# A change to a kernel

A Trainium2 kernel in Tile. Each change is traced through the code before it is run; then its result is given, and at the end why.

## The inputs

From the reference program:

~~~python
D_MODEL = 1024
BATCH = 1
SEQ = 512
DEPTH = 1
EPS = 1e-6
D_FF = 2816
MLA_HEADS = 8
MLA_Q_RANK = 384
MLA_KV_RANK = 256
MLA_NOPE = 64
MLA_ROPE = 32
MLA_V = 64
MLA_THETA = 10000.0
MLA_WIDTH = MLA_HEADS * MLA_V
DIL_HEADS = 8
DIL_HEAD_DIM = 64
DIL_PATTERNS = ((128, 1), (512, 4), (2048, 16))
DIL_WIDTH = DIL_HEADS * DIL_HEAD_DIM
ROPE_THETA = 500000.0
ROPE_DIM = DIL_HEAD_DIM // 4
N_BRANCH = 2
Q_BLOCK = 128
NEG = -1e30
IN_SPLITS = (MLA_Q_RANK, MLA_KV_RANK, MLA_ROPE, DIL_WIDTH, DIL_WIDTH, DIL_WIDTH, N_BRANCH * D_MODEL)
IN_DIM = int(sum(IN_SPLITS))
DEPTH_2 = 2
CHUNK = 64
N_MIXERS = 2
N_LAYERS_A = (DEPTH_2 + N_MIXERS - 1) // N_MIXERS
N_LAYERS_B = DEPTH_2 // N_MIXERS
CONV_A_WIDTH = 31
CONV_B_WIDTH = 3
N_GROUPS = 4
EXPERTS_PER_GROUP = 8
N_EXPERTS = N_GROUPS * EXPERTS_PER_GROUP
TOP_K = 2
D_EXPERT = D_MODEL // 2
ROUTE_BLOCK = 128
ALPHA = (2.0 * DEPTH_2) ** 0.25
BETA = (8.0 * DEPTH_2) ** -0.25
LN_EPS = 1e-5
_drawn_inputs = setup_inputs
def setup_inputs(seed=0):
    out = dict(first_inputs(seed))
    for name, value in second_inputs(seed + 1).items():
        if name != "x":
            out[name + "_2"] = value
    return out
def setup_inputs(seed=0):
    import zlib
    import numpy as np
    out = dict(_drawn_inputs(seed))
    spreads = {}
    factors = {'a_b_in_2': 8.0,
     'a_b_dw_2': 8.0,
     'a_ln_g_2': 8.0,
     'a_ln_b_2': 8.0,
     'a_b_out_2': 4.026,
     'ffn_ln_g_2': 2.944,
     'ffn_ln_b_2': 3.198,
     'r_b_group_2': 4.534,
     'r_b_expert_2': 5.727}
    for name, (base, spread) in spreads.items():
        noise = np.random.default_rng([zlib.crc32(name.encode()), seed]).standard_normal(out[name].shape)
        drawn = base * np.exp(spread * noise) if base else spread * noise
        out[name] = __import__('jax').numpy.asarray(drawn.astype(out[name].dtype))
    for name, factor in factors.items():
        out[name] = (out[name] * factor).astype(out[name].dtype)
    return out
~~~

## The kernel

This version passes the check below. Parts that the changes do not touch are left out, as marked.

~~~python
import math
from contextlib import ExitStack
import numpy as np
import concourse.bass as bass
import concourse.tile as tile
from concourse import mybir
from concourse.bass import ds
from concourse._compat import with_exitstack
F32 = mybir.dt.float32
F32R = mybir.dt.float32r
BF = mybir.dt.bfloat16
I32 = mybir.dt.int32
# ... lines 13 to 16 left out
P = 128
T = 512
D = 1024
DC = 8
DFF = 2816
EPS = 1e-6
# ... lines 23 to 25 left out
NSLAB = 22
# ... lines 27 to 42 left out
def layout(inp):
    r = {}
    def tiles(w, order=None, width=256):
# ... lines 46 to 52 left out
    taps = np.zeros((32, D), np.float32)
    taps[:31] = inp["a_w_dw_2"][0]
    taps = taps.reshape(8, 4, 8, 4, 32).transpose(1, 4, 2, 0, 3).reshape(P, 256)
# ... lines 56 to 77 left out
    r["a_in"], r["a_out"] = tiles(inp["a_w_in_2"][0]), tiles(inp["a_w_out_2"][0])
# ... lines 79 to 153 left out
    def job(self, fn, alloc=(), free=(), blocks=(), pieces=(), splits=None):
        self.jobs.append(dict(fn=fn, alloc=list(alloc), free=list(free), blocks=list(blocks), pieces=list(pieces)))
        return len(self.jobs) - 1
# ... lines 157 to 160 left out
        for j, job in enumerate(self.jobs):
# ... lines 162 to 170 left out
        for job in self.jobs:
# ... lines 172 to 174 left out
        for j, job in enumerate(self.jobs):
# ... lines 176 to 207 left out
def body(ctx, tc, A, out, stop=99, dbg=None):
    nc = tc.nc
    vec, act, pe, pool, sp = nc.vector, nc.scalar, nc.tensor, nc.gpsimd, nc.sync
    drv = Drv(NSLAB)
    S = {}
    cp = ctx.enter_context(tc.tile_pool(name="cp", bufs=1))
    slab = ctx.enter_context(tc.tile_pool(name="slab", bufs=NSLAB))
    wk = ctx.enter_context(tc.tile_pool(name="wk", bufs=9))
    sm = ctx.enter_context(tc.tile_pool(name="sm", bufs=16))
    mmp = ctx.enter_context(tc.tile_pool(name="mmp", bufs=6, space=PSUM))
# ... lines 218 to 222 left out
    def w_(dt=F32, shape=(P, T)):
        return wk.tile(list(shape), dt, name=nm("w"), tag="w")
    def s_(n=16, dt=F32):
        return sm.tile([P, n], dt, name=nm("s"), tag="s")
    def mm_():
        return mmp.tile([P, T], F32, name=nm("mm"), tag="mm")
    def ax_():
        return axp.tile([P, T], F32, name=nm("ax"), tag="ax")
# ... lines 231 to 233 left out
        S[name] = slab.tile(list(shape), dt, name=nm(name), tag="slab")
# ... lines 235 to 250 left out
    def piece(name, src, kc, ncols=256):
        return dict(name=name, src=src, n=kc * ncols, pat="p (k n) -> p k n", dim=dict(k=kc))
    def blk(p, kc, c0, fn=None):
        return dict(piece=p, kc=kc, c0=c0, fn=fn)
    def run():
        print("slab peak without loads", drv.plan()[0])
        for job in drv.jobs:
# ... lines 258 to 266 left out
    def gemm(blocks, xh, xl, psums, mid=None):
# ... lines 268 to 282 left out
    onesf = cp.tile([P, P], F32, name="onesf")
# ... lines 284 to 292 left out
    def col(name, j):
        o = VOFF[name] + j
        return cols[:, o : o + 1]
    def mod(l, j, one=False):
        return (mods1 if one else mods)[:, l, j : j + 1]
    LNS = (("mix_ln_g_2", "mix_ln_b_2", 0, 0, 24), ("ffn_ln_g_2", "ffn_ln_b_2", 0, 1, 0), ("mix_ln_g_2", "mix_ln_b_2", 1, 1, 24))
    def mod_cols():
        flush()
        vec.tensor_tensor(gb, mods1[:, 0, 16:24], cols[:, VOFF["a_b_out_2"] : VOFF["a_b_out_2"] + 8], ALU.mult)
        for i, (g, b, l, lm, base) in enumerate(LNS):
            gc = cols[:, VOFF[g] + 8 * l : VOFF[g] + 8 * l + 8]
            bc = cols[:, VOFF[b] + 8 * l : VOFF[b] + 8 * l + 8]
            sc, sh = mods1[:, lm, base + 8 : base + 16], mods[:, lm, base : base + 8]
# ... lines 306 to 310 left out
        for l in range(2):
# ... lines 312 to 319 left out
            for c in range(DC):
                pe.matmul(ps[:, 64:100], onesf, rwt[:, l, c, :], start=(c == 0), stop=(c == DC - 1))
# ... lines 322 to 325 left out
    rwt = cp.tile([P, 2, DC, 36], F32, name="rwt")
# ... lines 327 to 333 left out
    def moe_consts():
# ... lines 335 to 342 left out
        act.dma_start(rows2, bass.AP(tensor=rw.tensor, offset=rw.offset + 2 * T, ap=[[0, P], [1, P]]))
        vec.tensor_copy(trib, tri)
        vec.memset(onesb, 1.0)
        pt = ax_()
        pe.transpose(pt[:, 0:P], rows2, ident)
# ... lines 348 to 385 stand in the diff
        return q
    def H(c):
        return S[f"h{c // 4}"][:, c % 4, :]
    def XH(c):
        return S[f"xh{c // 4}"][:, c % 4, :]
    def XL(c):
        return S[f"xl{c // 4}"][:, c % 4, :]
    SH4 = (P, 4, T)
    XAL = [(f"{a}{i}", SH4, F32R) for a in ("xh", "xl") for i in (0, 1)]
    XFR = [a[0] for a in XAL]
    def prep_rms(c, g, sq):
        x = H(c)
# ... lines 398 to 408 stand in the diff
        act.dma_start(cols, A["cols"])
        xv = A["xT"].rearrange("(c p) t -> p c t", p=P)
        for i in range(4):
            sp.dma_start(S[f"h{i // 2}"][:, 2 * (i % 2) : 2 * (i % 2) + 2, :], xv[:, 2 * i : 2 * i + 2, :])
        act.dma_start(cst, A["cst"])
        vec.memset(onesf, 1.0)
        vec.memset(mhalf, -0.5)
        act.activation(cact, cols[:, VOFF["c_2"] : VOFF["c_2"] + 8], AF.Silu)
        for i, n in enumerate(("ffn1_post_g", "ffn2_post_g")):
            vec.tensor_scalar(hpost[:, 8 * i : 8 * i + 8], cols[:, VOFF[n] : VOFF[n] + 8], 0.5, None, op0=ALU.mult)
    drv.job(start, alloc=[("h0", SH4, F32), ("h1", SH4, F32)])
    late_ = []
    def flush():
        todo = late_[:]
        late_.clear()
        for f in todo:
            f()
    def ada_side(l, j, p):
        acc = w_()[:, :256]
        for k in range(DC):
# ... lines 429 to 460 left out
        vec.tensor_scalar(kk, kk, M, M, op0=ALU.add, op1=ALU.subtract)
        for cc in (C1, C2, C3):
            vec.scalar_tensor_tensor(a, kk, -cc, a, op0=ALU.mult, op1=ALU.add)
        vec.tensor_scalar(a, a, tabc(i, 1), PI_LO, op0=ALU.add, op1=ALU.min)
# ... lines 465 to 482 left out
    def ffn(tag, wg, wu, wd):
# ... lines 484 to 493 left out
        def gu_job(cs):
            bl = []
            for c in cs:
                bl += [blk(gp[c // 2], DC, (c % 2) * P), blk(up[c // 2], DC, (c % 2) * P)]
            al = []
            for c in cs:
                n, o = hid_name(c)
                if o == 0:
                    al.append((n, (P, 2, 2, T), F32R))
            pc, side, al2 = take_side()
            def fn():
                ps = [mm_() for _ in bl]
                gemm(bl, XH, XL, ps)
                flush()
                R = st["R"]
                for i, c in enumerate(cs):
                    g = w_()
                    vec.tensor_tensor(g, ps[2 * i], R, ALU.mult)
                    s = w_()
                    act.activation(s, g, AF.Silu)
                    u = w_()
                    vec.tensor_tensor(u, ps[2 * i + 1], R, ALU.mult)
                    hd = w_()
                    vec.tensor_tensor(hd, u, s, ALU.mult)
                    act.activation(HID(c, 0), hd, AF.Copy)
                    vec.tensor_tensor(HID(c, 1), hd, f32(HID(c, 0)), ALU.subtract)
                if side:
                    side()
            fr = XFR if cs[-1] == 21 else []
            drv.job(fn, alloc=al + al2, free=fr, blocks=bl, pieces=pc)
        def d_jobs(q):
# ... lines 525 to 553 stand in the diff
        gu_job([0, 1])
        for c in range(2, 6):
            gu_job([c])
        for q in range(4):
            if q < 3:
                a, b = qs[q + 1]
                gu_job([a])
                d_jobs(q)
                for c in range(a + 1, b):
                    gu_job([c])
            else:
# ... lines 565 to 583 stand in the diff
                prep_rms(c, col(gname, c), st["sq"])
        return nxt
    def dump(name):
        if dbg and name in dbg:
            def fn():
                for c in range(DC):
                    sp.dma_start(dbg[name][c * P : (c + 1) * P, :], H(c))
            drv.job(fn)
    def dump2(name, sl, n=4):
        if dbg and name in dbg:
            def fn():
                for c in range(n):
                    a = S[sl][:, c, :]
                    sp.dma_start(dbg[name][c * P : (c + 1) * P, :], a.bitcast(F32) if a.dtype != F32 else a)
            drv.job(fn)
    n1 = rms_next("ffn1_pre_g")
    def first_prep():
        for c in range(DC):
            n1(c)
        n1(None)
    drv.job(first_prep, alloc=XAL)
# ... lines 605 to 615 left out
    def tblk(arr, j, kc=DC, width=256):
        per = width // P
        p = shared((arr, j // per), lambda: piece(f"{arr}{j // per}", A[arr][j // per], kc, width))
        return blk(p, kc, (j % per) * P)
    def gjob(bl, xh, xl, evac, alloc=(), free=(), mid=False):
        def fn():
            ps = [mm_() for _ in bl]
            gemm(bl, xh, xl, ps, flush if mid else None)
            flush()
            for i, p_ in enumerate(ps):
                evac(i, p_)
        drv.job(fn, alloc=alloc, free=free, blocks=bl)
    def proj(js, evac, alloc=(), free=()):
        gjob([tblk("w_in", j) for j in js], XH, XL, evac, alloc, free)
    def to_tok(src, dst, j):
        pt = ax_()
        for t in range(4):
            pe.transpose(pt[:, t * P : (t + 1) * P], src[:, t * P : (t + 1) * P], ident)
        act.activation(dst[:, :, j * P : (j + 1) * P], pt.rearrange("p (t f) -> p t f", t=4), AF.Copy)
    def ev_low(n, c, ps):
        t = S[n][:, c, :]
        vec.tensor_tensor(t, ps, st["R"], ALU.mult)
        if c == 0:
            st[n] = Sum()
        st[n].add(square(t))
    def CQ(c, i):
        return S[f"cqs{c // 2}"][:, c % 2, i, :]
    def CK(c, i):
# ... lines 644 to 650 stand in the diff
                for c in range(nch):
                    t = w_()
                    vec.scalar_tensor_tensor(t, S[src][:, c, :], col(g, c), R, op0=ALU.mult, op1=ALU.mult)
                    act.activation(dst(c, 0), t, AF.Copy)
                    vec.tensor_tensor(dst(c, 1), t, f32(dst(c, 0)), ALU.subtract)
        late_.append(apply)
    proj([0, 1, 2, 3], lambda i, ps: ev_low(*(("cqr", i) if i < 3 else ("ckr", 0)), ps),
         alloc=[("cqr", SH4, F32), ("ckr", SH4, F32)])
    def ev_kr(i, ps):
        if i == 0:
            ev_low("ckr", 1, ps)
            late_.append(low_stats)
        else:
            t = w_()
            vec.tensor_tensor(t, S["tab"][:, 1 + i, :], st["R"], ALU.mult)
# ... lines 666 to 672 left out
    def ev_d(name, j0, sc):
        def ev(i, ps):
            q0 = w_()
            vec.scalar_tensor_tensor(q0, ps, sc, st["R"], op0=ALU.mult, op1=ALU.mult)
# ... lines 677 to 688 left out
            vec.tensor_tensor(t, ps, st["R"], ALU.mult)
# ... lines 690 to 746 left out
    def turn(i):
        for kc in range(4):
            pt = ax_()
# ... lines 750 to 756 left out
        vn, on = ("vd", "ob") if i < 8 else ("va", "oa")
# ... lines 758 to 768 left out
    drv.job(ld_mask, alloc=[("mask", SH4, F32)])
    for i in range(17):
        al, fr = [], []
# ... lines 772 to 786 left out
        def fn(i=i):
            if i < 16:
                scores(i)
            if i:
                turn(i - 1)
                if i % 2 == 0:
                    values(i - 1)
            if i >= 13:
                for c in (2 * (i - 13), 2 * (i - 13) + 1):
                    prep_rms(c, col("mix_pre_g", c), None)
        drv.job(fn, alloc=al, free=fr)
    dump2("oah", "oah")
    dump2("obh", "obh")
    YAL = [(f"{a}{i}", SH4, F32R) for a in ("yh", "yl") for i in (0, 1)]
# ... lines 801 to 808 left out
    for c in range(DC):
        def ev_g(i, ps, c=c):
            t = w_()
            vec.tensor_tensor(t, ps, st["R"], ALU.mult)
            act.activation(t, t, AF.Sigmoid, bias=col("b_gate", 8 * i + c))
            st[f"gm{i}"] = t
        gjob([tblk("w_in", 20 + c), tblk("w_in", 28 + c)], XH, XL, ev_g, alloc=YAL if c == 0 else [],
             free=XFR if c == 7 else [])
        bl = [tblk("w_ba", c, 4, 512), tblk("w_bb", c, 4, 512)]
        def fn1(c=c, bl=bl):
            ps = [mm_() for _ in range(2)]
            m = [st["gm0"], st["gm1"]]
            for i, o in enumerate(("oa", "ob")):
                gemm(bl[i : i + 1], lambda k: S[o + "h"][:, k, :], lambda k: S[o + "l"][:, k, :], ps[i : i + 1])
# ... lines 823 to 826 left out
        drv.job(fn1, blocks=bl, free=["oah", "oal", "obh", "obl"] if c == 7 else [])
    def simple_out(arr, xh, xl, evac, frees, alloc):
        for a, b in ((0, 4), (4, 6), (6, 8)):
            gjob([tblk(arr, j) for j in range(a, b)], xh, xl, lambda i, ps, a=a: evac(a + i, ps),
                 alloc=alloc if a == 0 else [], free=frees if b == 8 else [], mid=True)
    def ev_mix(c, ps):
        f = S[f"mf{c // 4}"][:, c % 4, :]
# ... lines 834 to 840 stand in the diff
    if stop <= 2:
        run()
        return
    drv.job(moe_consts)
    ffn("r", A["ffn2_g"], A["ffn2_u"], A["ffn2_d"])
    while sides:
        pc, side, al = take_side()
        drv.job(side, pieces=pc, alloc=al)
    def ada_next(c):
        if c is not None:
# ... lines 851 to 855 left out
        return
    class Stat:
        def __init__(self, on_pe=False):
            self.on_pe = on_pe
# ... lines 860 to 896 stand in the diff
            vec.tensor_scalar(m, m, 0.0, LN_EPS, op0=ALU.max, op1=ALU.add)
            r = s_(8)
            pool.tensor_tensor(r[:, 0:4], m, mhalf, op=ALU.pow)
# ... lines 900 to 911 stand in the diff
    def conv_a():
        def U(s, g):
            return S[f"ua{s}"][:, 1024:1564] if g == 0 else S[f"ub{s}"][:, 540 * (g - 1) : 540 * g]
        def W(s):
# ... lines 916 to 920 left out
        drv.job(zero, alloc=[(n, (P, w), F32) for n, w in (("ua0", 1564), ("ub0", 1620), ("ua1", 1564), ("ub1", 1620))])
        def taps(c):
            o = CWOFF + 32 * c
            pool.tensor_tensor(W(c % 2), eye32.rearrange("p (o m) -> p o m", o=1).to_broadcast([P, 32, 32]),
                               cols[:, o : o + 32].rearrange("p (i o) -> p i o", o=1).to_broadcast([P, 32, 32]), op=ALU.mult)
        def conv(c):
            s = c % 2
            ps = mm_()
            for j in range(8):
                for g in range(4):
                    pe.matmul(ps[32 * g : 32 * g + 32, :], W(s)[:, 4 * j + g, :], U(s, g)[:, 4 * j : 4 * j + T],
                              start=(j == 0), stop=(j == 7))
            o = CV(c)
            b = col("a_b_dw_2", c)
            if c == 0:
                st["ln"] = Stat()
                act.activation(o, ps, AF.Identity, bias=b)
                def first():
                    st["ln"].shift(o)
                    vec.tensor_tensor(o, o, st["ln"].sh, ALU.subtract)
                    st["ln"].add(o)
                late_.append(first)
# ... lines 943 to 976 stand in the diff
            L.rows()
            for c in range(DC):
                z = L.apply(c, CV(c))
                act.activation(z, z, AF.Silu, bias=col("a_ln_b_2", c), scale=col("a_ln_g_2", c))
                to_y(c, z)
        drv.job(ln, alloc=YAL, free=["cv0", "cv1"])
    NAT = [(f"nat{i}", (P, 2, D), F32) for i in range(2)]
    def ev_res(l):
        def nat(t):
            return S[f"nat{t // 2}"][:, t % 2, :]
        def turn_rows(hf):
            for t in range(4):
                pt = mm_()
                for c in range(4):
                    pe.transpose(pt[:, c * P : (c + 1) * P], H(4 * hf + c)[:, t * P : (t + 1) * P], ident)
                if hf:
                    st[f"nt{t}"] = pt
                else:
                    act.activation(nat(t)[:, 0:T], pt, AF.Copy)
        def router(c):
            for t in range(4):
                pe.matmul(st["pl"][:, t * 36 : (t + 1) * 36], H(c)[:, t * P : (t + 1) * P], rwt[:, l, c, :],
                          start=(c == 0 and t == 0), stop=(c == DC - 1), skip_group_check=True)
        def ev(c, ps):
            vec.scalar_tensor_tensor(H(c), ps, mod(l, 16 + c, True), H(c), op0=ALU.mult, op1=ALU.add)
            if c == 0:
                L = st["ln"] = Stat()
# ... lines 1004 to 1027 left out
    def rows_out(l):
        r = st["ln"].r
        for t in range(4):
            sc, b = r[:, t : t + 1], r[:, 4 + t : 5 + t]
# ... lines 1032 to 1035 left out
    def conv_b():
        for c in range(DC):
            bl = [tblk("b_in", 8 * i + c) for i in range(3)]
            def fn(c=c, bl=bl):
                ps = [mm_() for _ in bl]
                gemm(bl, XH, XL, ps)
                g = w_()
                act.activation(g, ps[1], AF.Copy)
                up = slab.tile([P, 2 + T], F32, name=nm("up"), tag="slab")
                vec.memset(up[:, 0:2], 0.0)
                vec.tensor_tensor(up[:, 2:], ps[2], g, ALU.mult)
                o = w_()
                vec.tensor_scalar(o, up[:, 0:T], col("b_w_dw_2", c), None, op0=ALU.mult)
                for j in (1, 2):
                    vec.scalar_tensor_tensor(o, up[:, j : j + T], col("b_w_dw_2", 8 * j + c), o, op0=ALU.mult, op1=ALU.add)
                vec.tensor_tensor(o, ps[0], o, ALU.mult)
                to_y(c, o)
            al = YAL + [("up_", SH4, F32), ("up2_", SH4, F32)] if c == 0 else []
# ... lines 1054 to 1061 left out
    def route(l, pl):
# ... lines 1063 to 1065 left out
        L = lg[:, 0:144].rearrange("p (t n) -> p t n", t=4)
# ... lines 1067 to 1081 left out
        vec.tensor_reduce(gm, G, axis=AX.X, op=ALU.max)
# ... lines 1083 to 1087 left out
        vec.tensor_scalar(w4, w4b, 0.0, BIGI, op0=ALU.is_lt, op1=ALU.mult)
# ... lines 1089 to 1091 left out
        vec.tensor_reduce(gi, W4, axis=AX.X, op=ALU.min)
        vec.tensor_tensor(W4, i4, b3(gi, 4), ALU.not_equal)
        vec.tensor_scalar(w4, w4, NEG, None, op0=ALU.mult)
        W4x = w4.rearrange("p (t n o) -> p t n o", t=4, o=1).to_broadcast([P, 4, 4, 8])
        vec.tensor_tensor(W1.rearrange("p t (g e) -> p t g e", g=4), E.rearrange("p t (g e) -> p t g e", g=4), W4x, ALU.add)
        m1, m2, e1 = s_(4), s_(4), s_(4)
# ... lines 1098 to 1127 left out
        def row(i):
            pb = ax_()
# ... lines 1130 to 1138 left out
        def rest():
            c2 = cnt.rearrange("p (a b) -> p a b", b=2)
            fl = s_(16)
            vec.tensor_tensor(fl.rearrange("p (a o) -> p a o", o=1), c2[:, :, 0:1], c2[:, :, 1:2], ALU.max)
            fi = s_(16, I32)
            vec.tensor_scalar(fi, fl, 64.0, None, op0=ALU.is_gt)
            rb["flag"] = fi
            d, e, q = s_(4), s_(4), s_(4)
            act.activation(w4c, w4b, AF.Exp)
            vec.tensor_tensor(d, m2, m1, ALU.subtract)
            act.activation(e, d, AF.Exp)
            vec.tensor_reduce(gs, w4c.rearrange("p (t n) -> p t n", t=4), axis=AX.X, op=ALU.add)
            vec.tensor_scalar(q, e, 1.0, None, op0=ALU.add)
            vec.tensor_tensor(q, q, gs, ALU.mult)
            vec.reciprocal(cw[:, 8:12], q)
            vec.tensor_tensor(cw[:, 12:16], cw[:, 8:12], e, ALU.mult)
            row(2)
            row(3)
        return rest
    def slot_index(sc):
        rw = S["rowsl"]
        wc = s_(4)
        ix = s_(1, I32)
        j1 = w_()
        for i in range(2):
# ... lines 1164 to 1172 stand in the diff
                                     accum_out=wc[:, i : i + 1])
        vec.tensor_tensor(wc[:, 2:3], wc[:, 0:1], wc[:, 1:2], ALU.add)
        return wc[:, 2:3]
    def slot_onehot(sc, pt):
        rw = S["rowsl"]
        vec.tensor_scalar(pt, rw[:, 0, :], sc, None, op0=ALU.is_equal)
        vec.scalar_tensor_tensor(pt, rw[:, 1, :], sc, f32(pt), op0=ALU.is_equal, op1=ALU.add)
    def fetch(l, ix, xx):
        pool.indirect_dma_start(out=xx[:, 0, :], out_offset=None, in_=hrow[l][:, :],
                                in_offset=bass.IndirectOffsetOnAxis(ap=ix[:, :1], axis=0))
    def to_xe(l, xx):
        for h in range(2):
            pt = ax_()
            for k in range(4):
                o = (4 * h + k) * P
                pe.transpose(pt[:, k * P : (k + 1) * P], xx[:, 0, o : o + P], ident)
            for k in range(4):
                c = 4 * h + k
                o, i = xx[:, 1, c * P : (c + 1) * P], pt[:, k * P : (k + 1) * P]
                if h:
                    vec.tensor_scalar(o, i, lnc(2 * l, 0, c), lnc(2 * l, 1, c), op0=ALU.mult, op1=ALU.add)
                else:
                    act.activation(o, i, AF.Identity, bias=lnc(2 * l, 1, c), scale=lnc(2 * l, 0, c))
    def gate_up(half, xe, wts, pg, pu):
        for k4 in range(4):
            k = 4 * half + k4
            for ps, w in ((pg, wts[0:2]), (pu, wts[2:4])):
                for s in range(2):
                    o = k * P + 64 * s
                    pe.matmul(ps[64 * s : 64 * s + 64, :], xe[:, 1, o : o + 64], w[s][:, k4, :],
                              start=(k == 0), stop=(k == DC - 1))
    def hidden_a(pg, pu):
        s = w_()
        act.activation(s, pg, AF.Silu)
# ... lines 1207 to 1209 left out
    def hidden_b(hd, ht):
        pt = ax_()
        for k in range(4):
            pe.transpose(pt[:, k * P : (k + 1) * P], hd[:, k * P : (k + 1) * P], ident)
        act.activation(ht, pt, AF.Copy)
    def down(half, ht, wts, pd):
        for k2 in range(2):
            k = 2 * half + k2
            for n in range(2):
                for s in range(2):
                    pe.matmul(pd[n][64 * s : 64 * s + 64, :], ht[:, k * P + 64 * s : k * P + 64 * s + 64],
                              wts[s][:, k2, n * T : (n + 1) * T], start=(k == 0), stop=(k == 3))
    def weigh(pd, wc, ye):
        for n in range(2):
# ... lines 1224 to 1234 stand in the diff
    def whole_a(l, sc, xx, wg, wu, ht):
        fetch(l, slot_index(sc), xx)
        to_xe(l, xx)
        pg, pu = mm_(), mm_()
# ... lines 1239 to 1253 stand in the diff
            return dict(name=nme, src=src, n=2048, pat="p (k n) -> p k n", dim=dict(k=kc))
        def pieces(e):
            return ([epiece(f"g{l}_{e}_{h}", eg[e][h], 4) for h in range(2)],
                    [epiece(f"u{l}_{e}_{h}", eu[e][h], 4) for h in range(2)],
                    [epiece(f"d{l}_{e}_{h}", ed[e][h], 2) for h in range(2)])
        def prep():
            st["ln"].end()
            flush()
            st["rest"] = route(l, st["pl"])
        def residual():
            L, i = st["ln"], 2 * l
            L.rows()
            for c in range(DC):
                z = L.apply(c, H(c))
                act.activation(H(c), z, AF.Identity, bias=lnc(i, 3, c), scale=lnc(i, 2, c))
        NPAIR = 16
        ET = mybir.EngineType
        ENG = (ET.PE, ET.Activation, ET.DVE, ET.Pool)
        drv.job(prep, alloc=[("rowsl", SH4, F32)], free=["nat0", "nat1"])
        XX = [(f"xx{l}_{i}", HNAT, F32) for i in range(2)]
        XV = [(f"xv{l}", HNAT, F32)]
        YE = [(f"ye{l}_{i}", HNAT, F32R) for i in range(2)]
        cur = [dict() for _ in range(NPAIR)]
        ex = [(pieces(2 * p), pieces(2 * p + 1)) for p in range(NPAIR)]
        def more(c, engines=ENG[:3]):
            for arm in tc.Switch({e: c["v"] for e in engines}, 2):
                if arm == 1:
                    yield
        def ahead(p):
            if p >= NPAIR:
                return
            c = cur[p]
            c["sc"], c["sc2"] = s_(1), s_(1)
            vec.tensor_scalar(c["sc"], pcol[:, 0:1], float(2 * p * T), None, op0=ALU.add)
            vec.tensor_scalar(c["sc2"], pcol[:, 0:1], float(2 * p * T + 64), None, op0=ALU.add)
            fetch(l, slot_index(c["sc"]), S[f"xx{l}_{p % 2}"])
        def ahead2(p):
            if p >= NPAIR:
                return
            c = cur[p]
            c["v"] = nc.values_load(rb["flag"][0:1, p : p + 1], engines=ENG, min_val=0, max_val=1)
            for _ in more(c, (ET.DVE, ET.Pool)):
                fetch(l, slot_index(c["sc2"]), S[f"xv{l}"])
# ... lines 1297 to 1302 stand in the diff
        MAXB = 8
        tab = {}
        def rest_table():
            cnt = rb["cnt"]
            eid, base, cum, nb = s_(MAXB), s_(MAXB), s_(32), s_(32)
            eidi, nbi = s_(MAXB, I32), s_(1, I32)
            tab.update(eidi=eidi, nbi=nbi, base=base)
# ... lines 1310 to 1312 left out
            vec.tensor_tensor_scan(cum, onesf[:, 0:32], nb, 0.0, op0=ALU.mult, op1=ALU.add)
            tmp = s_(32)
            exs = s_(32)
            vec.tensor_tensor(exs, cum, nb, ALU.subtract)
            for i in range(MAXB):
# ... lines 1318 to 1320 left out
                vec.tensor_reduce(base[:, i : i + 1], tmp, axis=AX.X, op=ALU.max)
            vec.tensor_scalar(eid, eid, 31.0, None, op0=ALU.min)
            it = rows[:, 128 : 128 + MAXB]
            vec.tensor_tensor(base, it, base, ALU.subtract)
            vec.tensor_scalar(base, base, 128.0, 128.0, op0=ALU.mult, op1=ALU.add)
            vec.scalar_tensor_tensor(base, eid, 512.0, base, op0=ALU.mult, op1=ALU.add)
            vec.tensor_copy(eidi, eid)
            vec.tensor_copy(nbi, cum[:, 31:32])
        def rest():
            nblk = nc.values_load(tab["nbi"][0:1, 0:1], min_val=0, max_val=MAXB)
            with tc.For_i(0, nblk) as i:
                e = sp.value_load(tab["eidi"][0:1, ds(i, 1)], min_val=0, max_val=31)
                wt = {}
                for nme, src, kc in (("g", eg, 4), ("u", eu, 4), ("d", ed, 2)):
                    for h in range(2):
                        t = slab.tile([P, 2048], F32, name=nm("lw"), tag="slab")
                        v = t.rearrange("p (k n) -> p k n", k=kc)
                        sp.dma_start(v, src[ds(e, 1)].rearrange("a h p k n -> h p (a k) n")[h])
                        wt[nme, h] = v
                bs = s_(1)
# ... lines 1341 to 1350 stand in the diff
        for p in range(NPAIR):
            pA, pB = ex[p]
            c = cur[p]
            def gu_w(h, pA=pA, pB=pB):
                return [pA[0][h]["t"], pB[0][h]["t"], pA[1][h]["t"], pB[1][h]["t"]]
# ... lines 1356 to 1361 stand in the diff
                    gate_up(0, S[f"xv{l}"], gu_w(0), c["pg2"], c["pu2"])
                c["wc"] = slot_weight(c["sc"])
# ... lines 1364 to 1378 stand in the diff
            def f2(p=p, pA=pA, pB=pB, c=c):
                c["pd"] = [mm_(), mm_()]
                down(0, c["ht"], [pA[2][0]["t"], pB[2][0]["t"]], c["pd"])
                if p + 1 < NPAIR:
                    to_xe(l, S[f"xx{l}_{(p + 1) % 2}"])
# ... lines 1384 to 1409 stand in the diff
            L.end()
            L.rows()
            for c in range(DC):
                z = L.apply(c, H(c))
                if last:
                    o = w_()
                    act.activation(o, z, AF.Identity, bias=col("ffn_ln_b_2", 8 + c), scale=col("ffn_ln_g_2", 8 + c))
                    sp.dma_start(out[c * P : (c + 1) * P, :], o)
                else:
                    t = w_()
                    vec.tensor_scalar(t, z, lnc(1, 0, c), lnc(1, 1, c), op0=ALU.mult, op1=ALU.add)
                    act.activation(XH(c), t, AF.Copy)
                    vec.tensor_tensor(XL(c), t, f32(XH(c)), ALU.subtract)
                    act.activation(H(c), z, AF.Identity, bias=lnc(1, 3, c), scale=lnc(1, 2, c))
        drv.job(ffn_ln, alloc=[] if last else XAL)
# ... lines 1425 to 1459 left out
~~~

## The check

Each version is built for the chip and then run in the instruction-level simulator with its race detector on. The run must end, and the outputs must be finite and agree with the reference within bounds. A version can fail by a data race, a semaphore race, a deadlock, NaN or inf, wrong values, a read of memory that it has not written, or a refusal by the build. The simulator fills memory that was never written with NaN and refuses most reads of bytes that still belong to an earlier tile. Tile gives a tile its slot at its first write; tiles of one tag take their slots in the order in which the code first writes them, while other ready work may be reordered; a deadlock over slots is found when the kernel is built.

## Change 1, to the kernel above

~~~diff
--- before.py
+++ after.py
@@ -348,38 +348,51 @@
         vec.tensor_copy(pcol[:, 0:1], pt[:, 0:1])
         pe.transpose(pt[:, P : 2 * P], rows[:, 128:256], ident)
         vec.tensor_copy(pcol[:, 1:2], pt[:, P : P + 1])
-    def token_cols(ssum):
-        ps = ax_()
-        for t in range(4):
-            pe.matmul(ps[:, t : t + 1], ssum[:, t * P : (t + 1) * P], onesf[:, 0:1], start=True, stop=True)
-        return ps[:, 0:4]
-    def bcast(c4):
+    def token_cols(sums, ps=None):
+        ps, begun = (ps, True) if ps is not None else (ax_(), False)
+        parts = [x.parts() for x in sums]
+        for j in range(2):
+            for i, p in enumerate(parts):
+                if j < len(p):
+                    for t in range(4):
+                        pe.matmul(ps[:, 4 * i + t : 4 * i + t + 1], p[j][:, t * P : (t + 1) * P], onesf[:, 0:1],
+                                  start=not begun, stop=(j == len(p) - 1), skip_group_check=True)
+                        begun = True
+        return ps[:, 0 : 4 * len(sums)]
+    def bcast(c4, copy=True):
         pb = ax_()
         for t in range(4):
             pe.transpose(pb[:, t * P : (t + 1) * P], c4[:, t : t + 1].to_broadcast([P, P]), ident)
+        if not copy:
+            return pb
         r = w_()
         act.activation(r, pb, AF.Copy)
         return r
-    def rstd_cols(ssum, n, eps):
-        ps = token_cols(ssum)
+    def rstd_cols(sums, n, eps):
+        ps = token_cols([sums])
         v = s_(4)
         vec.tensor_scalar(v, ps, 1.0 / n, eps, op0=ALU.mult, op1=ALU.add)
         r = s_(4)
         pool.tensor_tensor(r, v, mhalf, op=ALU.pow)
         return r
-    def rstd(ssum, n, eps):
-        return bcast(rstd_cols(ssum, n, eps))
+    def rstd(sums, n, eps, copy=True):
+        return bcast(rstd_cols(sums, n, eps), copy)
     class Sum:
         def __init__(self, eng=None):
             self.t = None
             self.eng = eng or vec
-        def add(self, x):
+            self.last = None
+        def add(self, x, final=False):
             if self.t is None:
                 self.t = x
+            elif final:
+                self.last = x
             else:
                 n = w_()
                 self.eng.tensor_tensor(n, self.t, x, op=ALU.add)
                 self.t = n
+        def parts(self):
+            return [x for x in (self.t, self.last) if x is not None]
     def square(x):
         q = w_()
         act.activation(q, x, AF.Square)
@@ -398,11 +411,12 @@
         act.activation(XH(c), x, AF.Copy, scale=g)
         vec.scalar_tensor_tensor(XL(c), x, g, f32(XH(c)), op0=ALU.mult, op1=ALU.subtract)
         if sq is not None:
-            sq.add(square(x))
+            sq.add(square(x), c == DC - 1)
     def prep_ada(c, l, base):
         t = w_()
-        vec.tensor_scalar(t, H(c), mod(l, base + 8 + c, True), mod(l, base + c), op0=ALU.mult, op1=ALU.add)
-        act.activation(XH(c), t, AF.Copy)
+        sc, sh = mod(l, base + 8 + c, True), mod(l, base + c)
+        act.activation(XH(c), H(c), AF.Identity, bias=sh, scale=sc)
+        act.activation(t, H(c), AF.Identity, bias=sh, scale=sc)
         vec.tensor_tensor(XL(c), t, f32(XH(c)), ALU.subtract)
     st = {}
     def start():
@@ -525,29 +539,32 @@
             a, b = qs[q]
             kq = b - a
             jobs = []
-            for n2 in range(4):
-                p = piece(f"{tag}d{q}_{n2}", wd[n2, :, a:b, :], kq)
-                bl = [blk(p, kq, 0), blk(p, kq, P)]
-                al = [(f"{tag}f{n2 // 2}", SH4, F32)] if q == 0 and n2 % 2 == 0 else []
+            for ns in ([(0,), (1,), (2,), (3,)] if q < 3 else [(0, 1), (2,), (3,)]):
+                bl, al = [], []
+                for n2 in ns:
+                    p = piece(f"{tag}d{q}_{n2}", wd[n2, :, a:b, :], kq)
+                    bl += [blk(p, kq, 0), blk(p, kq, P)]
+                    if q == 0 and n2 % 2 == 0:
+                        al.append((f"{tag}f{n2 // 2}", SH4, F32))
                 pc, side, al2 = take_side()
-                def fn(q=q, n2=n2, bl=bl, side=side, a=a):
+                def fn(q=q, n0=ns[0], bl=bl, side=side, a=a):
                     ps = [mm_() for _ in bl]
                     gemm(bl, lambda k: HID(a + k, 0), lambda k: HID(a + k, 1), ps)
                     flush()
-                    for i in range(2):
-                        c = 2 * n2 + i
+                    for i, p_ in enumerate(ps):
+                        c = 2 * n0 + i
                         f = S[f"{tag}f{c // 4}"][:, c % 4, :]
                         if q == 0:
-                            act.activation(f, ps[i], AF.Copy)
+                            act.activation(f, p_, AF.Copy)
                         else:
-                            vec.tensor_tensor(f, ps[i], f, ALU.add)
+                            vec.tensor_tensor(f, p_, f, ALU.add)
                         if q == 3:
                             if c == 0:
                                 st["fsq"] = Sum(vec)
-                            st["fsq"].add(square(f))
+                            st["fsq"].add(square(f), c == DC - 1)
                     if side:
                         side()
-                fr = [f"{tag}hid{q}_{i}" for i in range((kq + 1) // 2)] if n2 == 3 else []
+                fr = [f"{tag}hid{q}_{i}" for i in range((kq + 1) // 2)] if ns[-1] == 3 else []
                 jobs.append((fn, al + al2, fr, bl, pc))
             for fn, al, fr, bl, pc in jobs:
                 drv.job(fn, alloc=al, free=fr, blocks=bl, pieces=pc)
@@ -565,19 +582,19 @@
                 d_jobs(q)
     def post_rms(tag, gcol, nxt, frees=(), alloc=()):
         def fn():
-            R = rstd(st["fsq"].t, D, EPS)
+            R = rstd(st["fsq"], D, EPS, False)
             for c in range(DC):
                 f = S[f"{tag}f{c // 4}"][:, c % 4, :]
                 t = w_()
                 vec.scalar_tensor_tensor(t, f, gcol(c), R, op0=ALU.mult, op1=ALU.mult)
-                vec.tensor_tensor(H(c), H(c), t, ALU.add)
+                (pool if c % 2 else vec).tensor_tensor(H(c), H(c), t, op=ALU.add)
                 nxt(c)
             nxt(None)
         drv.job(fn, alloc=list(alloc), free=[f"{tag}f0", f"{tag}f1"] + list(frees))
     def rms_next(gname):
         def nxt(c):
             if c is None:
-                st["R"] = rstd(st["sq"].t, D, EPS)
+                st["R"] = rstd(st["sq"], D, EPS)
             else:
                 if c == 0:
                     st["sq"] = Sum(pool)
@@ -644,7 +661,7 @@
         return S["cks"][:, c, i, :]
     LOW = (("cqr", 384, 3, "q_norm_g", CQ), ("ckr", 256, 2, "kv_norm_g", CK))
     def low_stats():
-        rs = [rstd_cols(st[src].t, n, EPS) for src, n, _, _, _ in LOW]
+        rs = [rstd_cols(st[src], n, EPS) for src, n, _, _, _ in LOW]
         def apply():
             for (src, n, nch, g, dst), r in zip(LOW, rs):
                 R = bcast(r)
@@ -834,7 +851,7 @@
         act.activation(f, ps, AF.Copy)
         if c == 0:
             st["fsq"] = Sum()
-        st["fsq"].add(square(f))
+        st["fsq"].add(square(f), c == DC - 1)
     simple_out("w_out", YH, YL, ev_mix, YFR, [("mf0", SH4, F32), ("mf1", SH4, F32)])
     post_rms("m", lambda c: col("mix_post_g", c), rms_next("ffn2_pre_g"), alloc=XAL)
     dump("h2")
@@ -860,37 +877,27 @@
             self.s, self.q = Sum(pool), Sum(pool if on_pe else vec)
             self.ps = ax_() if on_pe else None
             self.n = 0
-            self.last = (None, None)
         def shift(self, y0):
             pb = ax_()
             pe.matmul(pb, onesf, y0, start=True, stop=True)
             self.sh = w_()
             act.activation(self.sh, pb, AF.Copy, scale=1.0 / P)
         def add(self, y, final=False):
-            if final:
-                self.last = (y, square(y))
-                return
             if self.on_pe:
                 for t in range(4):
                     pe.matmul(self.ps[:, t : t + 1], y[:, t * P : (t + 1) * P], onesf[:, 0:1],
                               start=(self.n == 0 and t == 0), stop=(self.n == DC - 1), skip_group_check=True)
             else:
-                self.s.add(y)
-            self.q.add(square(y))
+                self.s.add(y, final)
+            self.q.add(square(y), final)
             self.n += 1
         def end(self):
-            ps = self.ps or ax_()
-            parts = [[x for x in (a.t, b) if x is not None] for a, b in zip((self.s, self.q), self.last)]
-            begun = self.on_pe
-            for j in range(2):
-                for i in range(2):
-                    if j < len(parts[i]):
-                        for t in range(4):
-                            pe.matmul(ps[:, 4 * i + t : 4 * i + t + 1], parts[i][j][:, t * P : (t + 1) * P], onesf[:, 0:1],
-                                      start=not begun, stop=(j == len(parts[i]) - 1), skip_group_check=True)
-                            begun = True
+            ps = token_cols([self.s, self.q], self.ps) if not self.on_pe else None
+            if self.on_pe:
+                ps = self.ps[:, 0:8]
+                token_cols([self.q], self.ps[:, 4:8])
             v = s_(8)
-            vec.tensor_scalar(v, ps[:, 0:8], 1.0 / D, None, op0=ALU.mult)
+            vec.tensor_scalar(v, ps, 1.0 / D, None, op0=ALU.mult)
             m = s_(4)
             vec.tensor_tensor(m, v[:, 0:4], v[:, 0:4], ALU.mult)
             vec.tensor_tensor(m, v[:, 4:8], m, ALU.subtract)
@@ -900,12 +907,15 @@
             vec.scalar_tensor_tensor(r[:, 4:8], v[:, 0:4], -1.0, r[:, 0:4], op0=ALU.mult, op1=ALU.mult)
             self.r = r
         def rows(self):
-            self.R = bcast(self.r[:, 0:4])
-            self.N = bcast(self.r[:, 4:8])
+            self.p = [bcast(self.r[:, 4 * i : 4 * i + 4], False) for i in range(2)]
+            self.R, self.N = w_(), w_()
+            for x, p in zip((self.R, self.N), self.p):
+                act.activation(x, p, AF.Copy)
         def apply(self, c, y):
             z = w_()
-            vec.tensor_tensor(z, y, self.R, ALU.mult)
-            (pool if c % 2 else vec).tensor_tensor(z, z, self.N, op=ALU.add)
+            R, N = self.p if c == 0 else (self.R, self.N)
+            vec.tensor_tensor(z, y, R, ALU.mult)
+            (pool if c % 2 else vec).tensor_tensor(z, z, N, op=ALU.add)
             return z
     def CV(c):
         return S[f"cv{c // 4}"][:, c % 4, :]
@@ -943,34 +953,39 @@
             else:
                 vec.scalar_tensor_tensor(o, ps, b, st["ln"].sh, op0=ALU.add, op1=ALU.subtract)
                 st["ln"].add(o, c == DC - 1)
-        for c in range(DC + 1):
-            bl = [tblk("a_in", c), tblk("a_in", 8 + c)] if c < DC else []
-            def fn(c=c, bl=bl):
-                if c < DC:
-                    ps = [mm_() for _ in bl]
+        def gate(c, pa, pg):
+            s = c % 2
+            sg, u = w_(), w_()
+            act.activation(sg, pg, AF.Sigmoid, bias=col("a_b_in_2", 8 + c))
+            vec.scalar_tensor_tensor(u, pa, col("a_b_in_2", c), sg, op0=ALU.add, op1=ALU.mult)
+            taps(c)
+            for g in range(4):
+                for k in range(4):
+                    n = min(T, 510 + k)
+                    d = U(s, g)[32 * k : 32 * k + 32, 30 - k : 30 - k + n]
+                    x = u[32 * g : 32 * g + 32, 0:n]
+                    if (4 * g + k) % 8 < 5:
+                        vec.tensor_copy(d, x)
+                    else:
+                        act.activation(d, x, AF.Copy)
+        for cs, before, after in [((0, 1), (), ()), ((2,), (0,), (1,))] + [((c,), (), (c - 1,)) for c in range(3, 8)] + [((), (), (7,))]:
+            bl = [b for c in cs for b in (tblk("a_in", c), tblk("a_in", 8 + c))]
+            def fn(cs=cs, before=before, after=after, bl=bl):
+                ps = [mm_() for _ in bl]
+                if bl:
                     gemm(bl, XH, XL, ps)
                 flush()
-                if c < DC:
-                    s = c % 2
-                    sg, u = w_(), w_()
-                    act.activation(sg, ps[1], AF.Sigmoid, bias=col("a_b_in_2", 8 + c))
-                    vec.scalar_tensor_tensor(u, ps[0], col("a_b_in_2", c), sg, op0=ALU.add, op1=ALU.mult)
-                    taps(c)
-                    for g in range(4):
-                        for k in range(4):
-                            n = min(T, 510 + k)
-                            d = U(s, g)[32 * k : 32 * k + 32, 30 - k : 30 - k + n]
-                            x = u[32 * g : 32 * g + 32, 0:n]
-                            if (4 * g + k) % 8 < 5:
-                                vec.tensor_copy(d, x)
-                            else:
-                                act.activation(d, x, AF.Copy)
-                if c:
-                    conv(c - 1)
-                if c < DC:
+                for c in before:
+                    conv(c)
+                flush()
+                for i, c in enumerate(cs):
+                    gate(c, ps[2 * i], ps[2 * i + 1])
+                for c in after:
+                    conv(c)
+                for c in cs:
                     vec.tensor_scalar(H(c), H(c), ALPHA, gb[:, c : c + 1], op0=ALU.mult, op1=ALU.add)
-            drv.job(fn, blocks=bl, alloc=[("cv0", SH4, F32), ("cv1", SH4, F32)] if c == 0 else [],
-                    free=XFR if c == 7 else (["ua0", "ub0", "ua1", "ub1"] if c == 8 else []))
+            drv.job(fn, blocks=bl, alloc=[("cv0", SH4, F32), ("cv1", SH4, F32)] if 0 in cs else [],
+                    free=XFR if 7 in cs else (["ua0", "ub0", "ua1", "ub1"] if 7 in after else []))
         def ln():
             L = st["ln"]
             L.end()
@@ -1164,9 +1179,9 @@
             vec.scalar_tensor_tensor(j1, rw[:, i, :], sc, tokr, op0=ALU.is_equal, op1=ALU.mult, accum_out=wc[:, i : i + 1])
         vec.tensor_tensor(ix, wc[:, 0:1], wc[:, 1:2], ALU.add)
         return ix
-    def slot_weight(sc):
+    def slot_weight(sc, wc=None):
         rw = S["rowsl"]
-        wc = s_(4)
+        wc = s_(4) if wc is None else wc
         j1 = w_()
         for i in range(2):
             vec.scalar_tensor_tensor(j1, rw[:, i, :], sc, rw[:, 2 + i, :], op0=ALU.is_equal, op1=ALU.mult,
@@ -1224,11 +1239,12 @@
             a = slice(n * T, (n + 1) * T)
             act.activation(ye[:, 0, a], pd[n], AF.Copy, scale=wc)
             vec.scalar_tensor_tensor(ye[:, 1, a], pd[n], wc, f32(ye[:, 0, a]), op0=ALU.mult, op1=ALU.subtract)
-    def combine(l, ptile, ye, each=None):
+    def combine(l, terms, each=None):
         for c in range(DC):
             py = mm_()
-            for i in range(2):
-                pe.matmul(py, ye[:, i, c * P : (c + 1) * P], ptile, start=(i == 0), stop=(i == 1))
+            for n, (pt, ye) in enumerate(terms):
+                for i in range(2):
+                    pe.matmul(py, ye[:, i, c * P : (c + 1) * P], pt, start=(n == i == 0), stop=(i == 1 and n == len(terms) - 1))
             vec.scalar_tensor_tensor(H(c), py, mod(l, 40 + c, True), H(c), op0=ALU.mult, op1=ALU.add)
             if each:
                 each(c)
@@ -1239,15 +1255,14 @@
         for h in range(2):
             gate_up(h, xx, wg[h] + wu[h], pg, pu)
         hidden_b(hidden_a(pg, pu), ht)
-    def whole_b(l, sc, ye, wd, ht):
+    def whole_b(l, sc, ye, wd, ht, pt):
         wc = slot_weight(sc)
-        pt = w_(F32R)
         slot_onehot(sc, pt)
         pd = [mm_(), mm_()]
         for h in range(2):
             down(h, ht, wd[h], pd)
         weigh(pd, wc, ye)
-        combine(l, pt, ye)
+        combine(l, [(pt, ye)])
     def moe(l, last):
         eg, eu, ed = A["e_w_gate_2"][l], A["e_w_up_2"][l], A["e_w_down_2"][l]
         def epiece(nme, src, kc):
@@ -1297,6 +1312,7 @@
         def begin():
             ahead(0)
             ahead(1)
+            fix.update(ht=w_(), ht2=w_(), pt=w_(F32R), pt2=w_(F32R))
             st["rest"]()
             ahead2(0)
             to_xe(l, S[f"xx{l}_0"])
@@ -1341,10 +1357,24 @@
                 vec.tensor_copy(bs, tab["base"][:, ds(i, 1)])
                 sc = s_(1)
                 vec.tensor_tensor(sc, pcol[:, 1:2], bs, ALU.add)
-                ht = w_()
-                whole_a(l, sc, S[f"xx{l}_0"], [[wt["g", h]] * 2 for h in range(2)], [[wt["u", h]] * 2 for h in range(2)], ht)
-                whole_b(l, sc, S[f"ye{l}_0"], [[wt["d", h]] * 2 for h in range(2)], ht)
+                whole_a(l, sc, S[f"xx{l}_0"], [[wt["g", h]] * 2 for h in range(2)], [[wt["u", h]] * 2 for h in range(2)], fix["ht"])
+                whole_b(l, sc, S[f"ye{l}_0"], [[wt["d", h]] * 2 for h in range(2)], fix["ht"], fix["pt"])
         LW = [(f"lw{l}{i}_", (P, 2048), F32) for i in range(6)]
+        fix = {}
+        def close(p):
+            c = cur[p]
+            main = (c["pt"], S[f"ye{l}_{p % 2}"])
+            over = (c["pt2"], S[f"ye{l}_{(p + 1) % 2}"])
+            for arm in tc.Switch({e: c["v"] for e in ENG[:3]}, 2):
+                if arm == 0:
+                    if p < NPAIR - 1:
+                        combine(l, [main])
+                else:
+                    pd = [mm_(), mm_()]
+                    for h in range(2):
+                        down(h, c["ht2"], [e[2][h]["t"] for e in ex[p]], pd)
+                    weigh(pd, c["wc2"][:, 2:3], over[1])
+                    combine(l, [main, over] if p < NPAIR - 1 else [over])
         drv.job(begin, alloc=XX + XV + YE)
         drv.job(residual)
         dump(f"xm{l}")
@@ -1356,6 +1386,8 @@
             def f0(p=p, c=c, gu_w=gu_w):
                 c["pg"], c["pu"] = mm_(), mm_()
                 gate_up(0, S[f"xx{l}_{p % 2}"], gu_w(0), c["pg"], c["pu"])
+                if p:
+                    close(p - 1)
                 c["pg2"], c["pu2"] = mm_(), mm_()
                 for _ in more(c):
                     to_xe(l, S[f"xv{l}"])
@@ -1364,15 +1396,14 @@
             def f1(p=p, c=c, gu_w=gu_w):
                 gate_up(1, S[f"xx{l}_{p % 2}"], gu_w(1), c["pg"], c["pu"])
                 hd = hidden_a(c["pg"], c["pu"])
-                c["ht2"] = w_()
+                c.update(fix)
+                c["wc2"] = s_(4)
                 for _ in more(c):
                     gate_up(1, S[f"xv{l}"], gu_w(1), c["pg2"], c["pu2"])
                     hidden_b(hidden_a(c["pg2"], c["pu2"]), c["ht2"])
-                if p:
-                    combine(l, cur[p - 1]["pt"], S[f"ye{l}_{(p - 1) % 2}"])
-                c["ht"] = w_()
+                    slot_onehot(c["sc2"], c["pt2"])
+                    slot_weight(c["sc2"], c["wc2"])
                 hidden_b(hd, c["ht"])
-                c["pt"] = w_(F32R)
                 slot_onehot(c["sc"], c["pt"])
                 ahead(p + 2)
                 ahead2(p + 1)
@@ -1384,26 +1415,23 @@
             def f3(p=p, pA=pA, pB=pB, c=c):
                 down(1, c["ht"], [pA[2][1]["t"], pB[2][1]["t"]], c["pd"])
                 weigh(c["pd"], c["wc"], S[f"ye{l}_{p % 2}"])
-            def m2(p=p, pA=pA, pB=pB, c=c):
-                for _ in more(c):
-                    whole_b(l, c["sc2"], S[f"ye{l}_{(p + 1) % 2}"], [[pA[2][h]["t"], pB[2][h]["t"]] for h in range(2)], c["ht2"])
-            drv.job(f0, pieces=[pA[0][0], pB[0][0], pA[1][0], pB[1][0]])
-            drv.job(f1, pieces=[pA[0][1], pB[0][1], pA[1][1], pB[1][1]])
+            drv.job(f0, pieces=[pA[0][0], pB[0][0], pA[1][0], pB[1][0]] + (ex[p - 1][0][2] + ex[p - 1][1][2] if p else []))
             if p == 1:
                 drv.job(lambda: rest_table())
             if p == NPAIR - 1:
                 drv.job(lambda: rest(), alloc=LW, free=[a[0] for a in LW])
+            drv.job(f1, pieces=[pA[0][1], pB[0][1], pA[1][1], pB[1][1]])
             drv.job(f2, pieces=[pA[2][0], pB[2][0]])
             drv.job(f3, pieces=[pA[2][1], pB[2][1]])
-            drv.job(m2, pieces=[x for e in (pA, pB) for x in e[2]])
         def tail():
             L = st["ln"] = Stat(True)
             def each(c):
                 if c == 0:
                     L.shift(H(0))
                 vec.tensor_tensor(H(c), H(c), L.sh, ALU.subtract)
-                L.add(H(c))
-            combine(l, cur[NPAIR - 1]["pt"], S[f"ye{l}_{(NPAIR - 1) % 2}"], each)
+                L.add(H(c), c == DC - 1)
+            combine(l, [(cur[NPAIR - 1]["pt"], S[f"ye{l}_{(NPAIR - 1) % 2}"])], each)
+        drv.job(lambda: close(NPAIR - 1), pieces=ex[NPAIR - 1][0][2] + ex[NPAIR - 1][1][2])
         drv.job(tail, free=["rowsl"] + [a[0] for a in XX + XV + YE])
         def ffn_ln():
             L = st["ln"]
~~~

### Trace

1. Hunks in order.
- Reductions: `token_cols` takes Sum objects and an optional PSUM tile. `bcast` and `rstd` may return PSUM. `Sum` gains `last` and `parts`.
- `prep_rms` and `prep_ada`: a final flag; two ScalarE affines.
- `d_jobs`: at q=3 the first two pairs of chunks share a job (four `mm` tiles).
- `post_rms`: R stays in an `ax` bank; odd adds go to GpSimd.
- `low_stats` and `ev_mix`: new arguments.
- `Stat`: `end` uses `token_cols`; `rows` keeps two `ax` tiles for chunk 0.
- `conv_a`: job order changed; `gate` split out.
- `slot_weight`, `combine`, `whole_b`: new arguments.
- `moe`: four fixed `w` tiles, `close(p)` inside `f0(p+1)`, `m2` removed, `rest` moved before `f1(15)`.

2. Does the sum chain keep its PSUM bits right? With `ps=None`, `begun` is False, so only the very first matmul (j=0, i=0, t=0) has `start=True`. The other columns find their bits clear and overwrite. At j=1 the bits are set and the add happens. The Trainium skill's PSUM page describes exactly this: one clear per bank, later groups overwrite on disjoint columns. A Sum without `last` has one part, with `stop` at j=0. Closed.

3. The `on_pe` case: `token_cols([self.q], self.ps[:, 4:8])` has i=0, so it writes columns 4..7 of the bank, with `begun` True. Columns 0..3 began with `start=(self.n == 0 and t == 0)`. That clear covers the whole bank, so columns 4..7 overwrite on the first part and add on the second. In `tail`, `L.add(H(c), c == DC - 1)` still issues the matmul at c=7, because only the non-PE branch passes `final` to `s`. All eight chunks are counted, and `ps[:, 0:8]` is complete when `v` reads it.

4. Is a PSUM operand legal everywhere? In `post_rms`, `scalar_tensor_tensor(t, f, gcol(c), R, ...)` has `f` in a slab and R in PSUM: one PSUM tensor. The following add, possibly on `pool`, reads only H and `t`, both SBUF. In `apply`, `self.p` is used only at c=0, where `(pool if c % 2 else vec)` is `vec`; c=1 uses the SBUF copies. GpSimd never sees PSUM. ScalarE copies and VectorE reads of the same bank are two engines on one bank; Tile serializes same-bank pairs. Legal.

5. Can `ax` slots lock up? `axp` is on a left-out line; eight banks less six for `mm` leaves at most two. `rows` holds two tiles, both last read by `apply(0, ...)`, and nothing between them takes `ax_()`. In `post_rms`, R holds one; `nxt(c)` as printed takes none until `nxt(None)`, whose `token_cols` takes the second and whose `bcast` takes R's slot after the last R read. In `tail`, `L.ps` and the tile of `shift` make two. In `prep`, `st["pl"]` and the tile of `end` make two. No cycle.

6. `d_jobs` at q=3: ns=(0,1) gives blocks n2=0 with columns 0 and P, then n2=1. `c = 2 * n0 + i` runs 0..3, then 4,5 and 6,7. Four `mm` of six. `free` keys on `ns[-1] == 3`, which is the last job. Allocations at q=0 come from the single lists. `take_side` is called once less per ffn; its list is left out, but `while sides` drains the remainder after the second ffn.

7. `prep_ada`: `bias=sh, scale=sc` are `[P,1]` columns, and ScalarE computes func(scale*in+bias). XH and `t` come from the same H. XL is `t` minus XH. Nothing reads a stale value.

8. `conv_a` by hand. Job (0,1): four `mm`, gate(0) fills U(0) and W(0), gate(1) fills U(1) and W(1). Job (2): gemm, flush, conv(0) reads slot 0 and appends `first`; the second `flush()` runs it and sets `sh`. Then gate(2) overwrites slot 0, and conv(1) reads slot 1 with `sh` present. Job (3): gate(3) refills slot 1 after conv(1), then conv(2). Job (7): gate(7), conv(6), XFR freed. The last job: conv(7), with `final` true, frees `ua0` and the rest. `for c in cs` alone updates H, once per chunk. Order holds.

9. The fixed `w` tiles. `w_()` in `begin` reserves nothing until the first write in `f1(0)`. From then four of nine slots are held. In `f1` the peak is `hd`, the arm's `s`, its hidden result, and `j1`: eight if the left-out lines of `hidden_a` take one tile, and one slot spare. `tail` needs `pt`, `sh`, the running square, the new square and its sum: five, with the other three fixed tiles dead after `close(15)`. No lock.

10. Are they overwritten too early? `pt` of p is read in `close(p)` within `f0(p+1)`; the next write is in `f1(p+1)`, for p=14 in `rest`. `ht` is read in f2/f3. `ht2` and `pt2` are written under `v(p)` in `f1(p)` and read under the same `v(p)` in `close(p)`, so a read always has its write. `ye{(p+1)%2}` is written as overflow in `f0(p+1)` and again as main by `f3(p+1)`, after the combine. All three are ordered.

11. `rest` at p=15 sits between `f0(15)` and `f1(15)`. `close(14)` has finished with `pt` and `ye0`; f3(14) with `ht`; `xx0` was last read in f1(14). `f1(15)` rewrites `ht` and `pt` afterwards. PSUM: pg, pu, pg2, pu2 hold four `mm`, leaving two. `whole_a` takes two, `pd` takes them after `hidden_a`, and `py` after `weigh`. That fits exactly.

12. Is each contribution counted once? For p below 15, arm 0 adds main and arm 1 adds main and over. At p=15 arm 1 adds only over, and `tail` adds main. `start=(n == i == 0)` opens each chain once. Right.

13. `sm`: `rest_table` at p=1 adds eight tiles to flag, `cnt` (if an `s`), two pairs of sc/sc2, and wc: fifteen of sixteen by the printed lines. `rest_table` now precedes `f1(1)`, so the third sc pair is not yet alive. `wc2` is taken later.

14. Slabs: h 2, rowsl 1, xx 2, xv 1, ye 2 make eight of 22. `f0` adds eight pieces; LW at p=15 is six. `close` pieces are listed in the jobs that use them, so `["t"]` is live.

15. Weighing: no fault was found. The riskiest new access is the reuse of `fix["pt"]` and `ye0` by `rest`; `close(p - 1)` inside `f0`, ahead of the `rest` job, closes it. Left-out lines (`hidden_a`, the side list, `axp`) carry the remaining doubt. The forecast is a pass.

Verdict before the run: it passes the check (chance of passing: 77 in 100).

### Result

The version deadlocked.

~~~text
DeadlockException: Deadlock detected!
Tile mm_2562_15554 (needed by I-15553, BassTileSwitchBlock from kernel.py::1368) is waiting for a slot of tag 'mm' of pool 'mmp' (bufs=6); only 2 of that tag's slots are held (by mm_2560_15535, mm_2561_15536), but this control-flow block can't start until as many are free as its body uses.
Tile pc_2587_15700 (needed by I-15701, InstDMACopy from kernel.py::240) is waiting for a slot of tag 'slab' of pool 'slab' (bufs=22); all of that tag's slots are held by h0_1_95, h1_2_96, pc_2501_15179, pc_2502_15181, pc_2533_15386, pc_2534_15388, pc_2535_15390, pc_2536_15392, pc_2537_15394, pc_2538_15396, pc_2539_15398, pc_2540_15400, pc_2552_15487, pc_2553_15489, pc_2554_15491, pc_2555_15493, pc_2586_15698, rowsl_1636_10440, xv0_1668_10586, xx0_0_1666_10584, ye0_0_1669_10587, ye0_1_1670_10588.
If the tiles on a line above must be live at the same time, raise bufs= for their tag or give some of them another tag.
  line 1484, in kernel: with tile.TileContext(nc, schedule_with_timeline_sim=True) as tc:
~~~

## Trying a fix

The `mm` line is the root: the `Switch` in `close(14)` uses ten `mm` tiles in an arm, and four free of six are too few while `mm_2560` and `mm_2561`, the `pg` and `pu` of `f0(15)`, are held. For earlier pairs, `gate_up(1)` and `hidden_a` of `f1` can run ahead and free both. At p=15 the moved `rest` stands between: the `w` tiles in its loop precede the `s` of `hidden_a`, and its `mm` tiles follow those of `close(14)`, a cycle. `pc_2587` merely waits for slabs behind it. Step 11 ignored this whole-block demand. `rest` must run with no pair's PSUM open; after `f1(15)` it would overwrite that pair's `ht` and `pt`, so `close(14)` and `rest` belong before `f0(15)`.

~~~diff
--- before.py
+++ after.py
@@ -1387,5 +1387,5 @@
                 c["pg"], c["pu"] = mm_(), mm_()
                 gate_up(0, S[f"xx{l}_{p % 2}"], gu_w(0), c["pg"], c["pu"])
-                if p:
+                if 0 < p < NPAIR - 1:
                     close(p - 1)
                 c["pg2"], c["pu2"] = mm_(), mm_()
@@ -1416,9 +1416,12 @@
                 down(1, c["ht"], [pA[2][1]["t"], pB[2][1]["t"]], c["pd"])
                 weigh(c["pd"], c["wc"], S[f"ye{l}_{p % 2}"])
-            drv.job(f0, pieces=[pA[0][0], pB[0][0], pA[1][0], pB[1][0]] + (ex[p - 1][0][2] + ex[p - 1][1][2] if p else []))
+            late = ex[p - 1][0][2] + ex[p - 1][1][2] if p else []
+            if p == NPAIR - 1:
+                drv.job(lambda: close(NPAIR - 2), pieces=late)
+                drv.job(lambda: rest(), alloc=LW, free=[a[0] for a in LW])
+                late = []
+            drv.job(f0, pieces=[pA[0][0], pB[0][0], pA[1][0], pB[1][0]] + late)
             if p == 1:
                 drv.job(lambda: rest_table())
-            if p == NPAIR - 1:
-                drv.job(lambda: rest(), alloc=LW, free=[a[0] for a in LW])
             drv.job(f1, pieces=[pA[0][1], pB[0][1], pA[1][1], pB[1][1]])
             drv.job(f2, pieces=[pA[2][0], pB[2][0]])
~~~

After `f3(14)` both `pd` tiles are released, so `close(14)` and then the loop of `rest` can have all six `mm` slots before `pg` of pair 15 is written. `ye0`, `pt`, `ht` and `xx0_0` are finished by then. Four fixed `w` tiles leave five for the loop, which likely uses four. Base slabs and `LW` make 14 of 22, leaving eight for prefetched weights. The left-out planner and values never yet simulated carry the risk; a pass is likelier. Chance of passing: 77 in 100.

The patched version passed the check.

The pass confirms that `close(14)` and then `rest`, placed before `f0(15)`, remove the deadlock in this build; the patched version was not run on a chip. It cures the fault. It gives up, for pair 15 alone, issuing `gate_up(0, ...)` ahead of `close(14)` and of the loop of `rest`. In the forecast, the four `w` tiles of the loop rest on left-out lines of `hidden_a`, as its "likely" says. No other printed place needs mending.

## Why change 1 failed

The message gives the deciding rule: a control-flow block starts only when as many slots are free as its body uses. With four free refused, the need is above four, likely capped at six. Before the change, `rest` stood after `f1(15)`, whose `hidden_a` had already read `pg` and `pu`, and the loop took its own `ht` and `pt`, so nothing of that pair was overwritten.

On a chip. The build stops while the instructions are being ordered, so no program exists and nothing reaches a chip.

The trace in hindsight. Step 11's "That fits exactly" counted tiles live at one moment, reusing slots inside the body, and never applied a whole-block reservation. It had `pg, pu, pg2, pu2` held across `rest`, leaving two slots for a loop body that calls `mm_()` twelve times; all four are read out only in `f1(15)`, after the loop. That alone was a warning. No step counted the `mm_()` calls of the Switch in `close` against the slots open in `f0`.

Step 9 counted `w` slots but not the order of their first writes. Steps 11 and 15 checked overwrites by `rest` only as hazards, not as waits on `close(14)`.

Step 14 summed eight fixed slabs and eight pieces of one job; the message shows 15 pieces held at once, since later loads are issued ahead. Step 10's order of `pt` and `ye` holds, and the patched version relies on it: once `close(14)` has read both, the loop may reuse them.

To carry over. When a loop or Switch is placed or moved between the writer and the reader of open tiles, count the slots its whole body asks for, up to the `bufs` of the tag, not its live peak, and check whether the instruction that frees the open tiles must first-write a tag after that block.
